# A change to a kernel

A Trainium2 kernel in Tile. Each change is traced through the code before it is run; then its result is given, and at the end why.

## The inputs

From the reference program:

~~~python
D_MODEL = 2048
BATCH = 1
SEQ = 512
DEPTH = 1
N_MIXERS = 4
D_FF = 4 * D_MODEL
NORM_EPS = 1e-6
FNET_GROUPS = 8
FNET_GC = D_MODEL // FNET_GROUPS
CONV_WIDTH = 31
GRID_W = 64
NA_HEADS = 16
NA_HEAD_DIM = D_MODEL // NA_HEADS
NA_WIN_H = 8
NA_WIN_W = 16
NA_QCOLS = 16
NA_KBAND = 2 * NA_WIN_W
S5_GC = 16
S5_GROUPS = D_MODEL // S5_GC
S5_STATE = 64
kernel_name = "hybrid_fnet_conformer_natten_s5_encoder"
~~~

The reference program's inputs, by name, type and shape:

~~~text
x: float32 [1, 512, 2048]
mix_norm: float32 [1, 2048]
fnet_w: float32 [1, 2048, 2048]
fnet_b: float32 [1, 2048]
conv_w_in: float32 [0, 2048, 4096]
conv_b_in: float32 [0, 4096]
conv_w_dw: float32 [0, 31, 2048]
conv_b_dw: float32 [0, 2048]
conv_ln_g: float32 [0, 2048]
conv_ln_b: float32 [0, 2048]
conv_w_out: float32 [0, 2048, 2048]
conv_b_out: float32 [0, 2048]
na_w_qkv: float32 [0, 2048, 6144]
na_q_gain: float32 [0, 128]
na_k_gain: float32 [0, 128]
na_rpb: float32 [0, 16, 15, 31]
na_w_o: float32 [0, 2048, 2048]
s5_w_in: float32 [0, 2048, 2048]
s5_a_re: float32 [0, 2, 128, 64]
s5_a_im: float32 [0, 2, 128, 64]
s5_log_dt: float32 [0, 2, 128]
s5_b_re: float32 [0, 2, 128, 64, 16]
s5_b_im: float32 [0, 2, 128, 64, 16]
s5_c_re: float32 [0, 2, 128, 16, 64]
s5_c_im: float32 [0, 2, 128, 16, 64]
s5_d: float32 [0, 128, 16]
s5_w_glu: float32 [0, 2048, 4096]
mlp_norm: float32 [1, 2048]
mlp_w1: float32 [1, 2048, 8192]
mlp_w2: float32 [1, 8192, 2048]
~~~

## The kernel

This version passes the check below.

~~~python
from contextlib import ExitStack
import numpy as np
import concourse.bass as bass
import concourse.tile as tile
from concourse import mybir
from concourse._compat import with_exitstack
F32 = mybir.dt.float32
F32R = mybir.dt.float32r
AF = mybir.ActivationFunctionType
ALU = mybir.AluOpType
P = 128
S = 512
D = 2048
DFF = 8192
G = 8
GC = D // G
EPS = 1e-6
NP = 258
NQ = 256
NT = P + 2 + P
NF = D // P
NE = 8
ZR = 40
POOL_ADDS = (0, 1, 2, 4, 6, 8, 10, 12)
AHEAD = 3
ORDERED = (mybir.EngineType.PE, mybir.EngineType.Activation, mybir.EngineType.DVE, mybir.EngineType.Pool)
ORTHO = 1.0 / float(np.sqrt(S * GC))
_A = np.arange(128)
_B = np.r_[128, 255:128:-1]
_GROUPS = np.arange(G)[:, None] * GC
_COLS = (_GROUPS[:, :, None] + np.stack([_A, _B])[None]).ravel()
_HALF = np.arange(128)
_FIRST = np.r_[_HALF, 128, 256 - _HALF[1:]]
_ORDER = np.r_[_FIRST, S - _FIRST[1:], 256]
_C1 = [("cc", P + 1), ("ss", P - 1)]
_C2 = [("tab", 4 * NT), ("zq", 1), ("sx", 1)]
_C3 = [("ex", G * P), ("ones", P)]
def _offsets(parts):
    off, at = {}, 0
    for name, n in parts:
        off[name] = at
        at += n
    return off, at
def _constants():
    c = np.arange(P)
    odd = (c % 2).astype(np.float64)
    cc = np.cos(2 * np.pi * ((c[:, None] * c[None, :]) % GC) / GC)
    cc[0] = 1 - odd
    cc[:, 0] = 1 - odd
    ss = np.sin(2 * np.pi * ((c[:, None] * c[None, :]) % GC) / GC)
    c1 = [cc, odd[:, None], ss[:, 1:]]
    kp = np.r_[_HALF, 128, 0]
    kq = np.r_[128, _HALF[1:]]
    tabs = []
    for t in range(4):
        n = _ORDER.reshape(2, P, 2)[t // 2, :, t % 2, None]
        tabs += [np.cos(2 * np.pi * ((n * kp) % S) / S) * ORTHO, np.sin(2 * np.pi * ((n * kq) % S) / S) * ORTHO]
    zq = np.ones((P, 1))
    zq[0] = 0.0
    sx = np.where((np.arange(P)[:, None] % 16) < G, 1.0, -1.0)
    c2 = [*tabs, zq, sx]
    ex = np.zeros((P, G, P))
    for g in range(G):
        ex[g, g] = odd
        ex[32 + g, g] = odd
    c3 = [ex.reshape(P, G * P), np.ones((P, P))]
    return [np.concatenate(v, 1).astype(np.float32) for v in (c1, c2, c3)]
@with_exitstack
def fnet_mlp_kernel(ctx: ExitStack, tc, xt, xz, g1t, g2t, bt, wl, wx, w1, w2, c1, c2, c3, out):
    nc = tc.nc
    small = ctx.enter_context(tc.tile_pool(name="small", bufs=1))
    wraw = ctx.enter_context(tc.tile_pool(name="wraw", bufs=3))
    wspl = ctx.enter_context(tc.tile_pool(name="wspl", bufs=2))
    tmp = ctx.enter_context(tc.tile_pool(name="tmp", bufs=2))
    ps = ctx.enter_context(tc.tile_pool(name="ps", bufs=8, space=bass.MemoryType.PSUM))
    keep = ctx.enter_context(tc.tile_pool(name="keep", bufs=1))
    def f32(t):
        return t.bitcast(F32)
    def bank():
        return ps.tile([P, 512], F32, name="ps")
    def load_w(src):
        raw = wraw.tile([P, D], F32, name="raw", tag="raw")
        nc.sync.dma_start(out=raw, in_=src)
        return raw
    def w_tiles():
        hi = wspl.tile([P, D], F32R, name="w_hi", tag="w_hi")
        lo = wspl.tile([P, D], F32R, name="w_lo", tag="w_lo")
        return hi, lo
    def split_w(raw, hi=None, lo=None):
        if hi is None:
            hi, lo = w_tiles()
        nc.scalar.copy(out=hi, in_=raw)
        nc.vector.tensor_tensor(out=lo, in0=raw, in1=f32(hi), op=ALU.subtract)
        return hi, lo
    def mm3(out_ps, l_hi, l_lo, r_hi, r_lo, start, stop):
        nc.tensor.matmul(out_ps, l_hi, r_hi, start=start, stop=False)
        nc.tensor.matmul(out_ps, l_hi, r_lo, start=False, stop=False)
        nc.tensor.matmul(out_ps, l_lo, r_hi, start=False, stop=stop)
    def rsqrt(pool, v, shape, tag):
        sq = pool.tile(shape, F32, name=f"sq_{tag}")
        nc.scalar.activation(out=sq, in_=v, func=AF.Sqrt)
        y = pool.tile(shape, F32, name=f"y_{tag}")
        nc.vector.reciprocal(out=y, in_=sq)
        t = pool.tile(shape, F32, name=f"t_{tag}")
        nc.vector.tensor_tensor(out=t, in0=y, in1=y, op=ALU.mult)
        nc.vector.tensor_tensor(out=t, in0=t, in1=v, op=ALU.mult)
        nc.vector.tensor_scalar(out=t, in0=t, scalar1=-0.5, scalar2=1.5, op0=ALU.mult, op1=ALU.add)
        r = pool.tile(shape, F32, name=f"r_{tag}")
        nc.vector.tensor_tensor(out=r, in0=y, in1=t, op=ALU.mult)
        return r
    def in_program_order(first):
        info = mybir.DependencyInfo(mybir.DependencyClass.NoSync, mybir.DependencyReason.DATA)
        ahead = {}
        for ins in nc.cur_bb.bb.instructions[first:]:
            if ins.engine in ORDERED:
                if ins.engine in ahead:
                    tc.add_manual_dep(ins, ahead[ins.engine], info, reason="program order")
                ahead[ins.engine] = ins.name
    start = len(nc.cur_bb.bb.instructions)
    warm = small.tile([P, 1], F32, name="warm")
    nc.vector.memset(warm, 1.0)
    nc.scalar.activation(out=warm, in_=warm, func=AF.Sqrt)
    g1_sb = small.tile([P, NF], F32, name="g1_sb")
    g2_sb = small.tile([P, NF], F32, name="g2_sb")
    b_sb = small.tile([P, NF], F32, name="b_sb")
    ones = small.tile([P, 2], F32, name="ones")
    ones_r = small.tile([P, P], F32R, name="ones_r")
    pq = tc.alloc_tile_pool(name="pq", bufs=1, side="right")
    p_hi = [pq.tile([P, NP], F32R, name=f"p_hi{g}") for g in range(G)]
    p_lo = [pq.tile([P, NP], F32R, name=f"p_lo{g}") for g in range(G)]
    q_hi = [pq.tile([P, NQ], F32R, name=f"q_hi{g}") for g in range(G)]
    q_lo = [pq.tile([P, NQ], F32R, name=f"q_lo{g}") for g in range(G)]
    xs = pq.tile([P, NP], F32R, name="xs")
    wxs = pq.tile([P, D], F32R, name="wxs")
    ph = tc.alloc_tile_pool(name="ph", bufs=1, side="right")
    ph2 = tc.alloc_tile_pool(name="ph2", bufs=2, side="right")
    o1, n1 = _offsets(_C1)
    o2, n2 = _offsets(_C2)
    o3, n3 = _offsets(_C3)
    c1_sb = ph.tile([P, n1], F32, name="c1_sb")
    c2_sb = ph.tile([P, n2], F32, name="c2_sb")
    ex_r = ph.tile([P, G * P], F32R, name="ex_r")
    x1 = [keep.tile([P, S], F32, name=f"x1_{f}") for f in range(NF)]
    xz_sb = ph.tile([P, 2 * S + 2], F32, name="xz_sb")
    z8 = ph.tile([P, S], F32R, name="z8")
    wx_raw = wraw.tile([P, D], F32, name="wx_raw", tag="raw")
    nc.scalar.dma_start(out=c1_sb, in_=c1)
    nc.scalar.dma_start(out=g1_sb, in_=g1t)
    nc.scalar.dma_start(out=xz_sb[0:ZR], in_=xz)
    for f in range(NF):
        nc.sync.dma_start(out=x1[f], in_=xt[f * P:(f + 1) * P, :])
    nc.vector.memset(f32(ex_r), 0.0)
    nc.vector.memset(f32(z8), 0.0)
    nc.vector.memset(ones, 1.0)
    nc.vector.memset(wx_raw, 0.0)
    nc.gpsimd.dma_start(out=ex_r[0:ZR], in_=c3[0:ZR, o3["ex"]:o3["ex"] + G * P])
    for t in [*p_hi, *p_lo, xs]:
        nc.gpsimd.memset(f32(t)[:, 257:NP], 0.0)
    nc.sync.dma_start(out=c2_sb, in_=c2)
    for o in (0, 32, 64):
        nc.sync.dma_start(out=wx_raw[o:o + 2 * G, :], in_=wx)
    ccx = c1_sb[:, o1["cc"]:o1["cc"] + P + 1]
    ssx = c1_sb[:, o1["ss"]:o1["ss"] + P - 1]
    tab = c2_sb[:, o2["tab"]:o2["tab"] + 4 * NT]
    zq = c2_sb[:, o2["zq"]:o2["zq"] + 1]
    sx = c2_sb[:, o2["sx"]:o2["sx"] + 1]
    def chunk(v, t):
        return v.rearrange("p (h k q) -> p h q k", h=2, q=2)[:, t // 2, t % 2]
    H = D // 2
    raw = ph.tile([P, G, 4, 256], F32, name="raw")
    acc = tmp.tile([P, 2, S], F32, name="acc", tag="tmp")
    squared = {}
    def square(f):
        sq = ph2.tile([P, S], F32, name="sq", tag="s", bufs=4)
        nc.scalar.activation(out=sq, in_=x1[f], func=AF.Square)
        squared[f] = sq
        part = int(f not in POOL_ADDS)
        eng = nc.vector if part else nc.gpsimd
        mine = [i for i in range(NF) if (i not in POOL_ADDS) == part]
        if f == mine[1]:
            eng.tensor_tensor(out=acc[:, part], in0=squared[mine[0]], in1=sq, op=ALU.add)
        elif f > mine[1]:
            eng.tensor_tensor(out=acc[:, part], in0=acc[:, part], in1=sq, op=ALU.add)
    def fold_channels(g):
        xa, xb = x1[2 * g], x1[2 * g + 1]
        s = ph2.tile([P, S], F32, name="s", tag="s", bufs=4)
        ee = ph2.tile([P, S], F32, name="ee")
        oo = ph2.tile([P, S], F32, name="oo")
        ga = g1_sb[:, 2 * g:2 * g + 1]
        nc.scalar.mul(out=s, in_=xb, mul=g1_sb[:, 2 * g + 1:2 * g + 2])
        nc.vector.scalar_tensor_tensor(out=oo, in0=xa, scalar=ga, in1=s, op0=ALU.mult, op1=ALU.subtract)
        nc.vector.scalar_tensor_tensor(out=ee, in0=xa, scalar=ga, in1=s, op0=ALU.mult, op1=ALU.add)
        return ee, oo
    def selfpaired():
        z0, z1 = xz_sb[0:ZR, 0:S], xz_sb[0:ZR, S:2 * S]
        zh = ph2.tile([P, S], F32R, name="zh", tag="s", bufs=4)
        nc.scalar.mul(out=z1, in_=z1, mul=xz_sb[0:ZR, 2 * S + 1:2 * S + 2])
        nc.vector.scalar_tensor_tensor(
            out=z0, in0=z0, scalar=xz_sb[0:ZR, 2 * S:2 * S + 1], in1=z1, op0=ALU.mult, op1=ALU.subtract
        )
        nc.scalar.copy(out=zh[32:ZR], in_=z0[32:ZR])
        nc.vector.tensor_tensor(out=z8[32:ZR], in0=z0[32:ZR], in1=f32(zh)[32:ZR], op=ALU.subtract)
        nc.scalar.copy(out=z8[0:G], in_=z0[0:G])
    def channel_dft(g, ee, oo):
        banks = [bank(), bank()]
        for t in range(4):
            o = (t % 2) * 256 + P + 1
            nc.tensor.matmul(banks[t // 2][:, o:o + P - 1], chunk(oo, t), ssx, start=True, stop=True)
        for t in range(4):
            o = (t % 2) * 256
            pb = banks[t // 2]
            nc.tensor.matmul(pb[:, o:o + P + 1], chunk(ee, t), ccx, start=True, stop=False)
            nc.tensor.matmul(pb[:, o:o + P], chunk(z8, t), ex_r[:, g * P:(g + 1) * P], start=False, stop=True)
        return banks
    def keep_raw(g, banks):
        for h, copy in enumerate((nc.vector.tensor_copy, nc.scalar.copy)):
            copy(out=raw[:, g, 2 * h:2 * h + 2], in_=banks[h].rearrange("p (t k) -> p t k", t=2))
    def square_sums():
        vp = bank()[:, :8]
        for t in range(4):
            for part in range(2):
                nc.tensor.matmul(
                    vp[:, 2 * t:2 * t + 2], chunk(acc[:, part], t), ones, start=part == 0, stop=part == 1
                )
        return vp
    def scale_tables(vp, f):
        mv = ph.tile([P, 4], F32, name="mv")
        nc.vector.tensor_scalar(
            out=mv, in0=vp.rearrange("p (t k) -> p t k", k=2)[:, :, 0], scalar1=1.0 / D, scalar2=EPS,
            op0=ALU.mult, op1=ALU.add,
        )
        folded[f] = fold(f)
        r1 = rsqrt(ph, mv, [P, 4], "r1")
        for t in range(4):
            ts = tab[:, t * NT:(t + 1) * NT]
            nc.vector.tensor_scalar(out=ts, in0=ts, scalar1=r1[:, t:t + 1], scalar2=None, op0=ALU.mult)
    def parity_products(lhs, lo, width):
        bk = bank()
        outs = bk[:, 0:width], bk[:, width:2 * width]
        for odd in (1, 0):
            for t in (odd, 3 - odd):
                nc.tensor.matmul(outs[odd], lhs(t), tab[:, t * NT + lo:t * NT + lo + width], start=t < 2, stop=t >= 2)
        return outs
    def cos_columns(even, odd):
        full = ph2.tile([P, NP], F32, name="full", tag="ee")
        nc.vector.tensor_tensor(out=full[:, 0:P], in0=even[:, 0:P], in1=odd[:, 0:P], op=ALU.add)
        nc.vector.tensor_tensor(out=full[:, P + 1:256], in0=even[:, 1:P], in1=odd[:, 1:P], op=ALU.subtract)
        nc.vector.tensor_tensor(
            out=full[:, P:257:P], in0=even[:, P:P + 2], in1=odd[:, P:P + 2], op=ALU.subtract
        )
        return full[:, :257]
    def sin_columns(even, odd):
        full = ph2.tile([P, NP], F32, name="full", tag="oo")
        nc.vector.tensor_tensor(out=full[:, 0:P], in0=odd, in1=even, op=ALU.add)
        nc.vector.tensor_tensor(out=full[:, P:256], in0=odd, in1=even, op=ALU.subtract)
        return full[:, :256]
    def odd_columns(odd_ps):
        odd = ph2.tile([P, P + 2], F32, name="odd", tag="s", bufs=4)[:, :odd_ps.shape[1]]
        nc.scalar.copy(out=odd, in_=odd_ps)
        return odd
    def position_dft(g):
        cp = parity_products(lambda t: raw[:, g, t, 0:P], 0, P + 2)
        sp = parity_products(lambda t: raw[:, g, t, P:], P + 2, P)
        return cp, sp
    def position_columns(cp, sp):
        c_odd, s_odd = odd_columns(cp[1]), odd_columns(sp[1])
        return cos_columns(cp[0], c_odd), sin_columns(sp[0], s_odd)
    def position_split(g, fp, fq):
        nc.scalar.copy(out=p_hi[g][:, :257], in_=fp)
        nc.scalar.mul(out=q_hi[g], in_=fq, mul=zq)
        nc.vector.tensor_tensor(out=p_lo[g][:, :257], in0=fp, in1=f32(p_hi[g])[:, :257], op=ALU.subtract)
        nc.vector.scalar_tensor_tensor(out=q_lo[g], in0=fq, scalar=zq, in1=f32(q_hi[g]), op0=ALU.mult, op1=ALU.subtract)
    def split_wx():
        nc.scalar.copy(out=wxs, in_=wx_raw)
        nc.gpsimd.tensor_tensor(out=wxs[64:128], in0=wx_raw[64:128], in1=f32(wxs)[64:128], op=ALU.subtract)
    def fold(f):
        if f >= NF:
            raw_w = load_w(w1[f - NF])
            return raw_w[:, :H], raw_w[:, H:]
        raw_w = load_w(wl[f])
        fw = tmp.tile([P, H], F32, name="fold", tag="tmp")
        nc.vector.tensor_tensor(out=fw, in0=raw_w[:, :H], in1=raw_w[:, H:], op=ALU.add)
        nc.vector.tensor_tensor(out=raw_w[:, :H], in0=raw_w[:, :H], in1=raw_w[:, H:], op=ALU.subtract)
        return fw, raw_w[:, :H]
    def split_high(f, src):
        hi, lo = w_tiles()
        w = src[0].shape[1]
        for i, part in enumerate(src):
            nc.scalar.copy(out=hi[:, i * w:(i + 1) * w], in_=part)
        return hi, lo
    def split_low(src, hi, lo, i):
        w = src[0].shape[1]
        cs = slice(i * w, (i + 1) * w)
        nc.vector.tensor_tensor(out=lo[:, cs], in0=src[i], in1=f32(hi[:, cs]), op=ALU.subtract)
    channels = {}
    pending = {}
    def emit_dft(g):
        pending[g] = channel_dft(g, *channels.pop(g))
    for g in range(G):
        square(2 * g)
        channels[g] = fold_channels(g)
        square(2 * g + 1)
        if g == 0:
            selfpaired()
        if g >= AHEAD:
            keep_raw(g - AHEAD, pending.pop(g - AHEAD))
        if g == G - 1:
            vp = square_sums()
        emit_dft(g)
    nc.gpsimd.dma_start(out=ones_r, in_=c3[:, o3["ones"]:o3["ones"] + P])
    folded = {}
    scale_tables(vp, 0)
    for g in sorted(pending):
        keep_raw(g, pending.pop(g))
    w_split = {}
    banks_f = (bank(), bank())
    def linear_p(f, gs, mp):
        hi, lo = w_split[f]
        for g in gs:
            cs = slice(g * P, (g + 1) * P)
            mm3(mp[:, :NP], hi[:, cs], lo[:, cs], p_hi[g], p_lo[g], g == 0, False)
    def linear_x(f, mp):
        nc.tensor.matmul(mp[:, :NP], wxs[:, f * P:(f + 1) * P], xs, start=False, stop=True)
    def linear_q(f, gs, mq):
        hi, lo = w_split[f]
        for g in gs:
            cs = slice(H + g * P, H + (g + 1) * P)
            mm3(mq[:, :NQ], hi[:, cs], lo[:, cs], q_hi[g], q_lo[g], g == 0, g == G - 1)
    mp, mq = banks_f
    xcol = ph.tile([P, 4, 16, G], F32, name="xcol")
    src = raw[:, :, :, P].rearrange("p g t -> p t g").unsqueeze(2)
    nc.vector.tensor_copy(out=xcol, in_=src.broadcast_to([P, 4, 16, G]))
    even, odd = parity_products(lambda t: xcol[:, t].rearrange("p a b -> p (a b)"), 0, P + 2)
    pend = {g: position_dft(g) for g in range(2)}
    cols = {}
    for g in range(G + 1):
        if g < G:
            cols[g] = position_columns(*pend.pop(g))
        if g == 0:
            w_split[0] = split_high(0, folded[0])
            for i in range(2):
                split_low(folded[0], *w_split[0], i)
        if g == 0:
            full = cos_columns(even, odd_columns(odd))
            nc.scalar.mul(out=xs[:, :257], in_=full, mul=sx)
            nc.vector.scalar_tensor_tensor(
                out=xs[32:64, :257], in0=full[32:64], scalar=sx[32:64], in1=f32(xs)[32:64, :257], op0=ALU.mult, op1=ALU.subtract
            )
        if g == 2:
            folded[1] = fold(1)
        if g == 4:
            w_split[1] = split_high(1, folded[1])
        if g == 5:
            for i in range(2):
                split_low(folded[1], *w_split[1], i)
        if g == 6:
            split_wx()
        if g:
            position_split(g - 1, *cols.pop(g - 1))
        if g + 2 < G:
            pend[g + 2] = position_dft(g + 2)
        if g:
            linear_p(0, [g - 1], mp)
            linear_q(0, [g - 1], mq)
    linear_x(0, mp)
    nc.sync.dma_start(out=g2_sb, in_=g2t)
    nc.sync.dma_start(out=b_sb, in_=bt)
    ph2.release()
    ph.release()
    hp_pool = ctx.enter_context(tc.tile_pool(name="hs", bufs=1))
    h_hi = [hp_pool.tile([P, S], F32R, name=f"h_hi{f}") for f in range(NF)]
    h_lo = [hp_pool.tile([P, S], F32R, name=f"h_lo{f}") for f in range(NF)]
    sqacc = hp_pool.tile([P, S], F32, name="sqacc")
    def evacuate(f, mp, mq):
        bf = b_sb[:, f:f + 1]
        xx = x1[f]
        both = bass.AP(tensor=mp.tensor, offset=mp.offset, ap=[mp.ap[0], (1, 2), (1, 256)])
        xv = xx.rearrange("p (t k) -> p t k", t=2)
        yield nc.vector.scalar_tensor_tensor(out=xv, in0=both, scalar=bf, in1=xv, op0=ALU.add, op1=ALU.add)
        yield nc.vector.tensor_tensor(out=xx[:, 1:256], in0=xx[:, 1:256], in1=mq[:, 1:256], op=ALU.subtract)
        yield nc.vector.tensor_tensor(out=xx[:, 256:511], in0=xx[:, 256:511], in1=mq[:, 1:256], op=ALU.add)
        yield nc.scalar.mul(out=h_hi[f], in_=xx, mul=g2_sb[:, f:f + 1])
    folded[2] = fold(2)
    for f in range(NF):
        if f:
            mp, mq = bank(), bank()
            linear_p(f, range(G), mp)
            linear_x(f, mp)
            linear_q(f, range(G), mq)
        n = f + 2
        w_split[n] = split_high(n, folded[n])
        ev = evacuate(f, mp, mq)
        next(ev)
        split_low(folded[n], *w_split[n], 0)
        next(ev)
        split_low(folded[n], *w_split[n], 1)
        for _ in ev:
            pass
        if f + 3 < NF + 2:
            folded[f + 3] = fold(f + 3)
    pq.release()
    for f in range(NF):
        nc.vector.scalar_tensor_tensor(
            out=h_lo[f], in0=x1[f], scalar=g2_sb[:, f:f + 1], in1=f32(h_hi[f]), op0=ALU.mult, op1=ALU.subtract
        )
    waiting = [bank(), bank()]
    for j in range(2):
        hi, lo = w_split[NF + j]
        for f in range(NF):
            cs = slice(f * P, (f + 1) * P)
            nc.tensor.matmul(waiting[j], hi[:, cs], h_hi[f], start=f == 0, stop=False)
            nc.tensor.matmul(waiting[j], lo[:, cs], h_hi[f], start=False, stop=False)
    for j in range(2):
        hi = w_split[NF + j][0]
        for f in range(NF):
            nc.tensor.matmul(waiting[j], hi[:, f * P:(f + 1) * P], h_lo[f], start=False, stop=f == NF - 1)
    in_program_order(start)
    ml = ctx.enter_context(tc.tile_pool(name="ml", bufs=1, side="right"))
    def mlp_norm_scale():
        sq = tmp.tile([P, 2, S], F32R, name="sq", tag="tmp")
        sq_hi, sq_lo = sq[:, 0], sq[:, 1]
        nc.scalar.copy(out=sq_hi, in_=sqacc)
        nc.vector.tensor_tensor(out=sq_lo, in0=sqacc, in1=f32(sq_hi), op=ALU.subtract)
        rp = bank()
        nc.tensor.matmul(rp, ones_r, sq_hi, start=True, stop=False)
        nc.tensor.matmul(rp, ones_r, sq_lo, start=False, stop=True)
        v = sqacc
        nc.vector.tensor_scalar(out=v, in0=rp, scalar1=1.0 / D, scalar2=EPS, op0=ALU.mult, op1=ALU.add)
        return rsqrt(ml, v, [P, S], "r2")
    for f in range(NF):
        if f == 0:
            nc.scalar.activation(out=sqacc, in_=x1[f], func=AF.Square)
        else:
            sqf = tmp.tile([P, 2, S], F32, name="sqf", tag="tmp")[:, 0]
            nc.scalar.activation(out=sqf, in_=x1[f], func=AF.Square)
            nc.vector.tensor_tensor(out=sqacc, in0=sqacc, in1=sqf, op=ALU.add)
    def mlp1_matmuls(j):
        hi, lo = split_w(load_w(w1[j]))
        hp = bank()
        for f in range(NF):
            cs = slice(f * P, (f + 1) * P)
            mm3(hp, hi[:, cs], lo[:, cs], h_hi[f], h_lo[f], f == 0, f == NF - 1)
        return hp
    a_hi = [None] * 8
    a_lo = [None] * 8
    def mlp1_activation(jj, hp, r2):
        ra = tmp.tile([P, 2, S], F32, name="ra", tag="tmp")
        rel, act = ra[:, 0], ra[:, 1]
        nc.vector.scalar_tensor_tensor(out=rel, in0=hp, scalar=0.0, in1=r2, op0=ALU.max, op1=ALU.mult)
        nc.vector.tensor_tensor(out=act, in0=rel, in1=rel, op=ALU.mult)
        a_hi[jj] = ml.tile([P, S], F32R, name=f"a_hi{jj}")
        a_lo[jj] = ml.tile([P, S], F32R, name=f"a_lo{jj}")
        nc.scalar.copy(out=a_hi[jj], in_=act)
        nc.vector.tensor_tensor(out=a_lo[jj], in0=act, in1=f32(a_hi[jj]), op=ALU.subtract)
    r2 = None
    for e in range(NE):
        for jj in range(8):
            if e or jj >= len(waiting):
                hp = mlp1_matmuls(e * 8 + jj)
                if r2 is None:
                    waiting.append(hp)
                    r2 = mlp_norm_scale()
                    for i, hp in enumerate(waiting):
                        mlp1_activation(i, hp, r2)
                else:
                    mlp1_activation(jj, hp, r2)
        for dp in range(8):
            hi, lo = split_w(load_w(w2[e * 8 + dp]))
            yp = [bank(), bank()]
            last = e == NE - 1 and dp == 7
            order = [(k, u) for u in range(2) for k in range(8)] if last else [(k, u) for k in range(8) for u in range(2)]
            for k, u in order:
                cs = slice(k * 256 + u * P, k * 256 + (u + 1) * P)
                mm3(yp[u], hi[:, cs], lo[:, cs], a_hi[k], a_lo[k], k == 0, k == 7)
            for u in range(2):
                d = dp * 2 + u
                nc.vector.tensor_tensor(out=x1[d], in0=x1[d], in1=yp[u], op=ALU.add)
                if e == NE - 1:
                    nc.sync.dma_start(out=out[d * P:(d + 1) * P, :], in_=x1[d])
def kernel(**inputs):
    import concourse.bacc as bacc
    from concourse.bass_utils import run_bass_kernel_spmd
    x = np.asarray(inputs["x"])[0]
    wf = np.asarray(inputs["fnet_w"])[0][:, _COLS]
    w1 = np.asarray(inputs["mlp_w1"])[0][_COLS]
    w2 = np.asarray(inputs["mlp_w2"])[0][:, _COLS]
    g1 = np.asarray(inputs["mix_norm"])[0]
    xt = x.T[:, _ORDER]
    wf4 = wf.reshape(G, GC, NF, P)
    c1, c2, c3 = _constants()
    xz = np.zeros((ZR, 2 * S + 2), x.dtype)
    for o in (0, 32):
        xz[o:o + G] = np.concatenate([xt[0::GC], xt[128::GC], g1[0::GC, None], g1[128::GC, None]], 1)
    arrays = {
        "xt": xt[_COLS],
        "xz": xz,
        "g1t": g1[_COLS].reshape(NF, P).T,
        "g2t": np.asarray(inputs["mlp_norm"])[0][_COLS].reshape(NF, P).T,
        "bt": np.asarray(inputs["fnet_b"])[0][_COLS].reshape(NF, P).T,
        "wl": np.stack([wf4[:, _A], wf4[:, _B]]).transpose(3, 2, 0, 1, 4).reshape(NF, P, D),
        "wx": np.concatenate([wf[0::GC], wf[128::GC]]),
        "w1": w1.reshape(NF, P, DFF // P, P).transpose(2, 1, 0, 3).reshape(DFF // P, P, D),
        "w2": w2.reshape(NE, 8, P, 8, 256).transpose(0, 3, 2, 1, 4).reshape(NE * 8, P, D),
        "c1": c1,
        "c2": c2,
        "c3": c3,
    }
    arrays = {f"in_{k}": np.ascontiguousarray(v) for k, v in arrays.items()}
    nc = bacc.Bacc("TRN2", target_bir_lowering=False, num_devices=1)
    args = [
        nc.dram_tensor(k, v.shape, mybir.dt.from_np(v.dtype), kind="ExternalInput").ap()
        for k, v in arrays.items()
    ]
    args.append(nc.dram_tensor("out_0", (D, S), F32, kind="ExternalOutput").ap())
    with tile.TileContext(nc) as tc:
        fnet_mlp_kernel(tc, *args)
    res = run_bass_kernel_spmd(nc, [arrays], core_ids=[0]).results[0]["out_0"]
    full = np.empty((S, D), np.float32)
    full[np.ix_(_ORDER, _COLS)] = res.T
    return full[None]
~~~

## The check

Each version is built for the chip and then run in the instruction-level simulator with its race detector on. The run must end, and the outputs must be finite and agree with the reference within bounds. A version can fail by a data race, a semaphore race, a deadlock, NaN or inf, wrong values, a read of memory that it has not written, or a refusal by the build. The simulator fills memory that was never written with NaN and refuses most reads of bytes that still belong to an earlier tile. Tile gives a tile its slot at its first write; tiles of one tag take their slots in the order in which the code first writes them, while other ready work may be reordered; a deadlock over slots is found when the kernel is built. The race detector takes semaphore waits and drains, with what follows from them, as order. Queue order serves between TensorE's matmuls and transposes, except in the row-tile case below; on another engine it does not order a compute instruction's write after an earlier compute instruction's read, whatever the distance. It also counts as data races, when nothing orders them, two engines on one PSUM bank and 32-partition quadrant, reads included; two matmuls from different row tiles of one tiling mode into one bank and quadrant; and two Pool instructions in which different Q7 cores both read or both write the same 16 partitions, the cores being counted from each operand's start partition. A wait on an engine's compute instruction covers its earlier compute instructions. Most reads of SBUF or PSUM bytes last written under another tensor's name are refused, padding included.

## Change 1, to the kernel above

~~~diff
--- before.py
+++ after.py
@@ -22,7 +22,11 @@
 NE = 8
 ZR = 40
 POOL_ADDS = (0, 1, 2, 4, 6, 8, 10, 12)
-AHEAD = 3
+AHEAD = 2
+WARM = 22
+EARLY = (6,)
+PACE = 2
+RAW_V = (1, 3)
 ORDERED = (mybir.EngineType.PE, mybir.EngineType.Activation, mybir.EngineType.DVE, mybir.EngineType.Pool)
 ORTHO = 1.0 / float(np.sqrt(S * GC))
 _A = np.arange(128)
@@ -120,6 +124,11 @@
     warm = small.tile([P, 1], F32, name="warm")
     nc.vector.memset(warm, 1.0)
     nc.scalar.activation(out=warm, in_=warm, func=AF.Sqrt)
+    idle = small.tile([P, P], F32, name="idle")
+    nc.vector.memset(idle, 0.0)
+    idle_ps = bank()
+    for _ in range(WARM):
+        nc.tensor.matmul(idle_ps[:, :P], idle, idle, start=True, stop=True)
     g1_sb = small.tile([P, NF], F32, name="g1_sb")
     g2_sb = small.tile([P, NF], F32, name="g2_sb")
     b_sb = small.tile([P, NF], F32, name="b_sb")
@@ -144,9 +153,9 @@
     xz_sb = ph.tile([P, 2 * S + 2], F32, name="xz_sb")
     z8 = ph.tile([P, S], F32R, name="z8")
     wx_raw = wraw.tile([P, D], F32, name="wx_raw", tag="raw")
-    nc.scalar.dma_start(out=c1_sb, in_=c1)
     nc.scalar.dma_start(out=g1_sb, in_=g1t)
     nc.scalar.dma_start(out=xz_sb[0:ZR], in_=xz)
+    nc.scalar.dma_start(out=c1_sb, in_=c1)
     for f in range(NF):
         nc.sync.dma_start(out=x1[f], in_=xt[f * P:(f + 1) * P, :])
     nc.vector.memset(f32(ex_r), 0.0)
@@ -171,19 +180,19 @@
     acc = tmp.tile([P, 2, S], F32, name="acc", tag="tmp")
     squared = {}
     def square(f):
-        sq = ph2.tile([P, S], F32, name="sq", tag="s", bufs=4)
-        nc.scalar.activation(out=sq, in_=x1[f], func=AF.Square)
-        squared[f] = sq
+        squared[f] = ph2.tile([P, S], F32, name="sq", tag="sq", bufs=3)
+        nc.scalar.activation(out=squared[f], in_=x1[f], func=AF.Square)
+    def add_square(f):
         part = int(f not in POOL_ADDS)
         eng = nc.vector if part else nc.gpsimd
         mine = [i for i in range(NF) if (i not in POOL_ADDS) == part]
         if f == mine[1]:
-            eng.tensor_tensor(out=acc[:, part], in0=squared[mine[0]], in1=sq, op=ALU.add)
+            eng.tensor_tensor(out=acc[:, part], in0=squared[mine[0]], in1=squared[f], op=ALU.add)
         elif f > mine[1]:
-            eng.tensor_tensor(out=acc[:, part], in0=acc[:, part], in1=sq, op=ALU.add)
+            eng.tensor_tensor(out=acc[:, part], in0=acc[:, part], in1=squared[f], op=ALU.add)
     def fold_channels(g):
         xa, xb = x1[2 * g], x1[2 * g + 1]
-        s = ph2.tile([P, S], F32, name="s", tag="s", bufs=4)
+        s = ph2.tile([P, S], F32, name="s", tag="s")
         ee = ph2.tile([P, S], F32, name="ee")
         oo = ph2.tile([P, S], F32, name="oo")
         ga = g1_sb[:, 2 * g:2 * g + 1]
@@ -193,14 +202,12 @@
         return ee, oo
     def selfpaired():
         z0, z1 = xz_sb[0:ZR, 0:S], xz_sb[0:ZR, S:2 * S]
-        zh = ph2.tile([P, S], F32R, name="zh", tag="s", bufs=4)
         nc.scalar.mul(out=z1, in_=z1, mul=xz_sb[0:ZR, 2 * S + 1:2 * S + 2])
         nc.vector.scalar_tensor_tensor(
             out=z0, in0=z0, scalar=xz_sb[0:ZR, 2 * S:2 * S + 1], in1=z1, op0=ALU.mult, op1=ALU.subtract
         )
-        nc.scalar.copy(out=zh[32:ZR], in_=z0[32:ZR])
-        nc.vector.tensor_tensor(out=z8[32:ZR], in0=z0[32:ZR], in1=f32(zh)[32:ZR], op=ALU.subtract)
-        nc.scalar.copy(out=z8[0:G], in_=z0[0:G])
+        nc.scalar.copy(out=z8[0:ZR], in_=z0)
+        nc.vector.tensor_tensor(out=z8[32:ZR], in0=z0[32:ZR], in1=f32(z8)[32:ZR], op=ALU.subtract)
     def channel_dft(g, ee, oo):
         banks = [bank(), bank()]
         for t in range(4):
@@ -213,7 +220,8 @@
             nc.tensor.matmul(pb[:, o:o + P], chunk(z8, t), ex_r[:, g * P:(g + 1) * P], start=False, stop=True)
         return banks
     def keep_raw(g, banks):
-        for h, copy in enumerate((nc.vector.tensor_copy, nc.scalar.copy)):
+        for h in range(2):
+            copy = nc.vector.tensor_copy if h == 0 and g in RAW_V else nc.scalar.copy
             copy(out=raw[:, g, 2 * h:2 * h + 2], in_=banks[h].rearrange("p (t k) -> p t k", t=2))
     def square_sums():
         vp = bank()[:, :8]
@@ -231,9 +239,12 @@
         )
         folded[f] = fold(f)
         r1 = rsqrt(ph, mv, [P, 4], "r1")
-        for t in range(4):
+        for t in (1, 0, 2, 3):
             ts = tab[:, t * NT:(t + 1) * NT]
-            nc.vector.tensor_scalar(out=ts, in0=ts, scalar1=r1[:, t:t + 1], scalar2=None, op0=ALU.mult)
+            if t % 3:
+                nc.vector.tensor_scalar(out=ts, in0=ts, scalar1=r1[:, t:t + 1], scalar2=None, op0=ALU.mult)
+            else:
+                nc.scalar.mul(out=ts, in_=ts, mul=r1[:, t:t + 1])
     def parity_products(lhs, lo, width):
         bk = bank()
         outs = bk[:, 0:width], bk[:, width:2 * width]
@@ -255,7 +266,7 @@
         nc.vector.tensor_tensor(out=full[:, P:256], in0=odd, in1=even, op=ALU.subtract)
         return full[:, :256]
     def odd_columns(odd_ps):
-        odd = ph2.tile([P, P + 2], F32, name="odd", tag="s", bufs=4)[:, :odd_ps.shape[1]]
+        odd = ph2.tile([P, P + 2], F32, name="odd", tag="sq", bufs=3)[:, :odd_ps.shape[1]]
         nc.scalar.copy(out=odd, in_=odd_ps)
         return odd
     def position_dft(g):
@@ -275,7 +286,7 @@
         nc.gpsimd.tensor_tensor(out=wxs[64:128], in0=wx_raw[64:128], in1=f32(wxs)[64:128], op=ALU.subtract)
     def fold(f):
         if f >= NF:
-            raw_w = load_w(w1[f - NF])
+            raw_w = load_w(w1[f - NF + len(EARLY)])
             return raw_w[:, :H], raw_w[:, H:]
         raw_w = load_w(wl[f])
         fw = tmp.tile([P, H], F32, name="fold", tag="tmp")
@@ -297,16 +308,22 @@
     def emit_dft(g):
         pending[g] = channel_dft(g, *channels.pop(g))
     for g in range(G):
-        square(2 * g)
+        if g == 0:
+            square(0)
         channels[g] = fold_channels(g)
-        square(2 * g + 1)
         if g == 0:
             selfpaired()
+        else:
+            square(2 * g)
+            add_square(2 * g - 2)
+            add_square(2 * g - 1)
+        square(2 * g + 1)
         if g >= AHEAD:
             keep_raw(g - AHEAD, pending.pop(g - AHEAD))
-        if g == G - 1:
-            vp = square_sums()
         emit_dft(g)
+    add_square(NF - 2)
+    add_square(NF - 1)
+    vp = square_sums()
     nc.gpsimd.dma_start(out=ones_r, in_=c3[:, o3["ones"]:o3["ones"] + P])
     folded = {}
     scale_tables(vp, 0)
@@ -329,18 +346,18 @@
     mp, mq = banks_f
     xcol = ph.tile([P, 4, 16, G], F32, name="xcol")
     src = raw[:, :, :, P].rearrange("p g t -> p t g").unsqueeze(2)
-    nc.vector.tensor_copy(out=xcol, in_=src.broadcast_to([P, 4, 16, G]))
-    even, odd = parity_products(lambda t: xcol[:, t].rearrange("p a b -> p (a b)"), 0, P + 2)
     pend = {g: position_dft(g) for g in range(2)}
+    w_split[0] = split_high(0, folded[0])
     cols = {}
     for g in range(G + 1):
         if g < G:
             cols[g] = position_columns(*pend.pop(g))
         if g == 0:
-            w_split[0] = split_high(0, folded[0])
+            nc.vector.tensor_copy(out=xcol, in_=src.broadcast_to([P, 4, 16, G]))
+            even, odd = parity_products(lambda t: xcol[:, t].rearrange("p a b -> p (a b)"), 0, P + 2)
             for i in range(2):
                 split_low(folded[0], *w_split[0], i)
-        if g == 0:
+        if g == 3:
             full = cos_columns(even, odd_columns(odd))
             nc.scalar.mul(out=xs[:, :257], in_=full, mul=sx)
             nc.vector.scalar_tensor_tensor(
@@ -369,8 +386,17 @@
     ph.release()
     hp_pool = ctx.enter_context(tc.tile_pool(name="hs", bufs=1))
     h_hi = [hp_pool.tile([P, S], F32R, name=f"h_hi{f}") for f in range(NF)]
-    h_lo = [hp_pool.tile([P, S], F32R, name=f"h_lo{f}") for f in range(NF)]
     sqacc = hp_pool.tile([P, S], F32, name="sqacc")
+    early = tc.alloc_tile_pool(name="early", bufs=1)
+    w_early = {}
+    hp_early = {}
+    todo = []
+    def early_products(n):
+        for _ in range(min(n, len(todo))):
+            j, f = todo.pop(0)
+            cs = slice(f * P, (f + 1) * P)
+            nc.tensor.matmul(hp_early[j], w_early[j][0][:, cs], h_hi[f], start=f == 0, stop=False)
+            nc.tensor.matmul(hp_early[j], w_early[j][1][:, cs], h_hi[f], start=False, stop=False)
     def evacuate(f, mp, mq):
         bf = b_sb[:, f:f + 1]
         xx = x1[f]
@@ -387,6 +413,7 @@
             linear_p(f, range(G), mp)
             linear_x(f, mp)
             linear_q(f, range(G), mq)
+            early_products(PACE)
         n = f + 2
         w_split[n] = split_high(n, folded[n])
         ev = evacuate(f, mp, mq)
@@ -396,26 +423,41 @@
         split_low(folded[n], *w_split[n], 1)
         for _ in ev:
             pass
+        if f in EARLY:
+            j = EARLY.index(f)
+            hi_j = early.tile([P, D], F32R, name=f"e_hi{j}")
+            lo_j = early.tile([P, D], F32R, name=f"e_lo{j}")
+            w_early[j] = split_w(load_w(w1[j]), hi_j, lo_j)
+            hp_early[j] = bank()
+            todo += [(j, i) for i in range(f)]
+        todo += [(j, f) for j in w_early]
         if f + 3 < NF + 2:
             folded[f + 3] = fold(f + 3)
     pq.release()
+    hl_pool = ctx.enter_context(tc.tile_pool(name="hl", bufs=1, side="right"))
+    h_lo = [hl_pool.tile([P, S], F32R, name=f"h_lo{f}") for f in range(NF)]
     for f in range(NF):
         nc.vector.scalar_tensor_tensor(
             out=h_lo[f], in0=x1[f], scalar=g2_sb[:, f:f + 1], in1=f32(h_hi[f]), op0=ALU.mult, op1=ALU.subtract
         )
-    waiting = [bank(), bank()]
+    early_products(len(todo))
+    waiting = [*hp_early.values()]
+    w_hi = [w_early[j][0] for j in range(len(EARLY))]
     for j in range(2):
         hi, lo = w_split[NF + j]
+        hp = bank()
         for f in range(NF):
             cs = slice(f * P, (f + 1) * P)
-            nc.tensor.matmul(waiting[j], hi[:, cs], h_hi[f], start=f == 0, stop=False)
-            nc.tensor.matmul(waiting[j], lo[:, cs], h_hi[f], start=False, stop=False)
-    for j in range(2):
-        hi = w_split[NF + j][0]
+            nc.tensor.matmul(hp, hi[:, cs], h_hi[f], start=f == 0, stop=False)
+            nc.tensor.matmul(hp, lo[:, cs], h_hi[f], start=False, stop=False)
+        waiting.append(hp)
+        w_hi.append(hi)
+    for hp, hi in zip(waiting, w_hi):
         for f in range(NF):
-            nc.tensor.matmul(waiting[j], hi[:, f * P:(f + 1) * P], h_lo[f], start=False, stop=f == NF - 1)
+            nc.tensor.matmul(hp, hi[:, f * P:(f + 1) * P], h_lo[f], start=False, stop=f == NF - 1)
+    early.release()
     in_program_order(start)
-    ml = ctx.enter_context(tc.tile_pool(name="ml", bufs=1, side="right"))
+    ml = ctx.enter_context(tc.tile_pool(name="ml", bufs=1))
     def mlp_norm_scale():
         sq = tmp.tile([P, 2, S], F32R, name="sq", tag="tmp")
         sq_hi, sq_lo = sq[:, 0], sq[:, 1]
~~~

### Trace

1. The hunks in order:
- Constants: `AHEAD` 3→2, and new `WARM`, `EARLY=(6,)`, `PACE`, `RAW_V`.
- Warm-up: `idle` (512 B per partition) and `idle_ps`, one bank of tag `ps`, with 22 matmuls.
- The `c1_sb` DMA moves behind two others on the ACT queue.
- `square`: own tag `sq`, 3 slots; the adds are split off as `add_square`; `s` falls to the pool's 2 slots.
- `selfpaired`: no `zh`; `z8[0:ZR]` is copied and rows 32:40 reduced in place.
- `keep_raw` and the table scaling are shared between ACT and DVE.
- `odd` moves to tag `sq`.
- `fold` index: `w1[f - NF + len(EARLY)]`.
- First loop: squares, adds and `square_sums` are reordered.
- `split_high(0)` comes earlier; `xcol` moves into g==0; the `xs` block moves from g==0 to g==3.
- Pools: `early`, `hl`, and `ml` on the left side; early MLP products.

2. Warm-up. `nc.vector.memset(idle, 0.0)` writes all of `idle` before the matmuls read it. Each matmul has `start=True` and writes 128 columns of one bank. Nothing reads `idle_ps`, and its slot is released after the last matmul. The operands are fp32 in SBUF and the output fp32 in PSUM, which the Trainium skill's PSUM page allows.

3. Is `z8` sound? `nc.scalar.copy(out=z8[0:ZR], in_=z0)` now fills rows 8–31 too. The host builds `xz = np.zeros(...)` and fills only rows 0–7 and 32–39, so rows 8–31 are finite zeros, and `ex` is nonzero only in rows 0–7 and 32–39. Row 32+g becomes z0 minus its rounded value, as before. In-place elementwise use with equal addresses is harmless.

4. Tag `sq`, 3 slots.
- g=0 writes sq0, sq1. g=1 writes sq2; `add_square(1)` on Pool frees 0 and 1; sq3 follows.
- g=2: sq4 takes a freed slot; `add_square(2)` frees 2; sq5 follows. Tile 3 stays, because for part 1 `mine=[3,5,7,...]` and it is read only at f=5.
- g=3: `square(6)` finds 3, 4 and 5 live, and `add_square(4)` stands after it in the code. Does that lock? The add runs on Pool, behind only `add_square(2)`, and needs sq4, already written by ACT. It does not need `square(6)`, so the slot comes free.
- Last trip: sq14 and sq15 are written, 12 and 13 added; 14 and 15 are added on DVE after the loop, before `square_sums`. All sixteen squares reach `acc`.

5. PSUM count. In the first loop `keep_raw(g-2)` precedes `emit_dft(g)`, so at most 4 banks are live, and `vp` makes 5. In the second loop the even/odd bank stays until g=3: two `position_dft` groups (4), even/odd (1), `mp` and `mq` (2) make 7 of 8. No lock over banks here.

6. Space. Per partition, small tiles rounded to 32 B.
- Left side: `small` 768+512=1280, `wraw` 24576, `wspl` 32768, `tmp` 8192, `keep` 32768, sum 99584.
- First phase, right side: `pq` 16896+16384+1056+8192=42528. `ph` is about 1024+4160+4096+4128+2048+32768+2048+160=50432. `ph2` is 9 slots of 2048=18432.
- Total 210976 against about 208 KiB: it fits by about 2 KiB.
- Last phase: 99584+34816 (`hs`)+40960 (`ml`)+32768 (`hl`)=208128, which fits. The middle phase with `early` is smaller: 99584+34816+16384+42528=193312.

7. Now the moved `xs` block. `if g == 3:` runs `full = cos_columns(even, odd_columns(odd))`, which allocates `ph2.tile([P, NP], F32, name="full", tag="ee")`. No `bufs` is given, so the tag has the 2 slots of `ph2` (`bufs=2`). Who holds the two slots at that point?
- g=0: `position_columns(0)` writes ee-tile c0. There is no split, since `if g:` is false.
- g=1: c1 is written, then `position_split(0)` reads c0 and frees it.
- g=2: c2 takes c0's slot, then `position_split(1)` frees c1.
- g=3: `cols[3]` is written at the top, so c3 takes c1's slot. Now c2 and c3 are live. Next in the code comes the `if g == 3:` block, which wants a third `ee` slot. Only after it comes `position_split(g - 1, *cols.pop(g - 1))` with g-1=2, the last reader of c2; c3's readers come at g=4.

In the old place, g==0, only c0 was live, so `full` had the second slot.

8. Can the reader of c2 overtake the block? c2 is read by `nc.scalar.copy(out=p_hi[g][:, :257], in_=fp)` on ACT and by `nc.vector.tensor_tensor(out=p_lo[g][:, :257], in0=fp, ...)` on DVE. Without further edges the p_lo subtraction could go ahead of the blocked first write of `full`. But `in_program_order(start)` gives each instruction on PE, Activation, DVE and Pool an edge to its predecessor on the same engine, for everything since `start`; this block lies in that range, as `start` is taken before `warm` and the call comes after the `waiting` matmuls. So on DVE:
- the write `full[:, 0:P]` needs a slot of `ee`;
- that slot needs c2 released;
- the release needs p_lo[2];
- p_lo[2] is behind the write of `full` on DVE.

The cycle closes. ACT has a second one: `nc.scalar.mul(out=xs[:, :257], in_=full, mul=sx)` precedes the p_hi[2] copy and waits on `full`. c3 cannot help, as its readers are later still. No third slot exists: `fold_channels` uses the same tag and its tiles are long released.

9. Remaining places.
- `odd` at g=3 takes one `sq` slot; c_odd and s_odd of g=3 are read before, so three suffice.
- `fold` loads w1[1], w1[2] for f=16, 17, while `early` takes w1[0]; `waiting` is then j=0,1,2, and the main loop starts at jj=3 by `jj >= len(waiting)`. Consistent.
- `early_products`: at f=6 `todo` receives 0..5 and then 6, each h_hi written before; f=0 is first with `start`. The remainder is drained after the loop by `early_products(len(todo))`. One open group sits in its own bank.
- Table scaling on ACT: `nc.scalar.mul(out=ts, in_=ts, mul=r1[:, t:t+1])` has a [P,1] fp32 scale, legal on SBUF.
- `hl` opens after `pq.release()`, and h_lo is first written after it. No fault seen.

10. Weighing. The `ee` cycle at g=3 holds on every schedule, since the edges fix DVE and ACT order and the tag has two slots. The space margin is thin but positive, and no race or value fault was found that would be met earlier. The forecast is that scheduling at build time finds no instruction able to proceed at the first write of `full`, and reports a deadlock.

Verdict before the run: it deadlocks (chance of passing: 4 in 100).

### Result

The version deadlocked.

~~~text
DeadlockException: Deadlock detected!
Tile raw_802 (needed by I-803, InstDMACopy from kernel.py::87) is waiting for a slot of tag 'raw' (without tag= or offset=, a tile's tag is its name) of pool 'wraw' (bufs=3); all of that tag's slots are held by raw_573, raw_787, wx_raw_170.
Tile full_611 (needed by I-612, InstTensorTensor from kernel.py::257) is waiting for a slot of tag 'ee' of pool 'ph2' (bufs=2); all of that tag's slots are held by full_566, full_602.
If the tiles on a line above must be live at the same time, raise bufs= for their tag or give some of them another tag.
  line 557, in kernel: with tile.TileContext(nc) as tc:
~~~

## Trying a fix

Steps 7 and 8 found this: `full_611` is the `xs` block's tile, and `full_566` and `full_602` are c2 and c3 in tag `ee` (bufs=2). The `raw_802` line likely follows: `wx_raw_170` and `raw_573` await `split_wx` and `split_low(folded[1], ...)`, both queued behind.

~~~diff
--- before.py
+++ after.py
@@ -358,10 +358,4 @@
             for i in range(2):
                 split_low(folded[0], *w_split[0], i)
-        if g == 3:
-            full = cos_columns(even, odd_columns(odd))
-            nc.scalar.mul(out=xs[:, :257], in_=full, mul=sx)
-            nc.vector.scalar_tensor_tensor(
-                out=xs[32:64, :257], in0=full[32:64], scalar=sx[32:64], in1=f32(xs)[32:64, :257], op0=ALU.mult, op1=ALU.subtract
-            )
         if g == 2:
             folded[1] = fold(1)
@@ -375,4 +369,10 @@
         if g:
             position_split(g - 1, *cols.pop(g - 1))
+        if g == 3:
+            full = cos_columns(even, odd_columns(odd))
+            nc.scalar.mul(out=xs[:, :257], in_=full, mul=sx)
+            nc.vector.scalar_tensor_tensor(
+                out=xs[32:64, :257], in0=full[32:64], scalar=sx[32:64], in1=f32(xs)[32:64, :257], op0=ALU.mult, op1=ALU.subtract
+            )
         if g + 2 < G:
             pend[g + 2] = position_dft(g + 2)
~~~

At g=3 `position_split(2)` now reads c2 before `full` is written, so `full` takes c2's slot beside c3. Both readers of `full` precede c4 at g=4. The even/odd bank still leaves at most 7 of 8 banks, `odd` still fits the three `sq` slots, and no space total changes. The risk is a later fault that the deadlock hid, in the `early`, `hl` and `ml` pools or in the values; the recount finds none. Chance of passing: 86 in 100.

The patched version passed the check.

The run confirms that moving the `xs` block behind `position_split` cures the slot cycle, and that nothing behind it fails the check; the patched version was not run on a chip. The move to g = 3 stays. Given up is the block's place ahead of group 2's split: `full` now waits for c2's readers. Tag `s`, whose two slots stand unused in that loop, is another place to mend.

## Why change 1 failed

The rule is that a tile's first write needs a free slot, and a slot that a tile has taken is free again only after the last use of that tile. `in_program_order` keeps a last read that the code places later on the same engine from going ahead. In the starting kernel the block ran at g = 0, where only group 0's tile was live and the second `ee` slot was free.

The trace in hindsight. The forecast was right. Steps 7 and 8 decided it, and both hold. The trace did not foresee the blocked `raw` tile that the message also lists. The space totals 210976, 208128 and 193312, the seven banks, and the three `sq` slots for `odd` recount as stated. The deadlocked run could not test the trace's data-race or value findings, since no program was built; the patched version then passed the whole check, so no second fault stood behind this one.

To carry over. When a block that allocates a shared-tag tile moves, as here to a later trip of a software-pipelined loop, count the tag's live tiles at that exact point. If they fill the tag's slots, check whether a program-order edge or a data dependency keeps the last use of every held tile behind the new tile's first write.
